# A change to a kernel

A Trainium2 kernel in raw Bass. Each change is traced through the code before it is run; then its result is given, and at the end why.

## The inputs

From the reference program:

~~~python
D_MODEL = 1024
BATCH = 1
SEQ = 512
DEPTH = 2
D_MIX = D_MODEL
D_A = D_MIX // 2
N_HEADS_A = 8
HEAD_DIM_A = D_A // N_HEADS_A
CHUNK = 128
D_B = D_MIX - D_A
N_GROUPS_B = 8
HYENA_ORDER = 2
N_PROJ_B = HYENA_ORDER + 1
SHORT_K = 3
IN_COLS = 2 * D_A + N_PROJ_B * D_B
FILTER_EMB = 33
FILTER_BANDS = (FILTER_EMB - 1) // 2
FILTER_WIDTH = 64
FILTER_OUT_SCALE = 0.1
DECAY_TARGET = 1e-2
FAST_DECAY_PCT = 0.3
SLOW_DECAY_PCT = 1.5
MAX_DECAY = math.log(DECAY_TARGET) / FAST_DECAY_PCT
MIN_DECAY = math.log(DECAY_TARGET) / SLOW_DECAY_PCT
D_FF = 2816
HALF_STEP = 0.5
RMS_EPS = 1e-6
LN_EPS = 1e-5
kernel_name = 'hybrid_gmlp_hyena_macaron_encoder'
_drawn_inputs = setup_inputs
def setup_inputs(seed: int = 0) -> dict:
    key = jax.random.key(seed)
    ks = iter(jax.random.split(key, 40))
    def nrm(shape, scale):
        return jax.random.normal(next(ks), shape, jnp.float32) * scale
    def gain(shape):
        return 1.0 + nrm(shape, 0.05)
    L = DEPTH
    return {
        'x': nrm((BATCH, SEQ, D_MODEL), 1.0),
        'ffn1_pre_g': gain((L, D_MODEL)),
        'ffn1_w_gate': nrm((L, D_MODEL, D_FF), D_MODEL ** -0.5),
        'ffn1_w_up': nrm((L, D_MODEL, D_FF), D_MODEL ** -0.5),
        'ffn1_w_down': nrm((L, D_FF, D_MODEL), D_FF ** -0.5),
        'ffn1_post_g': gain((L, D_MODEL)),
        'mix_pre_g': gain((L, D_MODEL)),
        'mix_w_in': nrm((L, D_MODEL, IN_COLS), D_MODEL ** -0.5),
        'gmlp_ln_g': gain((L, D_A)),
        'gmlp_ln_b': nrm((L, D_A), 0.02),
        'gmlp_w_s': nrm((L, N_HEADS_A, CHUNK, CHUNK), CHUNK ** -0.5),
        'gmlp_b_s': gain((L, N_HEADS_A, CHUNK)),
        'hy_conv_w': nrm((L, SHORT_K, N_PROJ_B * D_B), SHORT_K ** -0.5),
        'hy_conv_b': nrm((L, N_PROJ_B * D_B), 0.02),
        'hy_filt_w1': nrm((L, FILTER_EMB, FILTER_WIDTH), FILTER_EMB ** -0.5),
        'hy_filt_b1': nrm((L, FILTER_WIDTH), 0.1),
        'hy_filt_w2': nrm((L, FILTER_WIDTH, FILTER_WIDTH), FILTER_WIDTH ** -0.5),
        'hy_filt_b2': nrm((L, FILTER_WIDTH), 0.1),
        'hy_filt_w3': nrm((L, FILTER_WIDTH, FILTER_WIDTH), FILTER_WIDTH ** -0.5),
        'hy_filt_b3': nrm((L, FILTER_WIDTH), 0.1),
        'hy_filt_freq': gain((L, FILTER_WIDTH)),
        'hy_filt_w_out': nrm((L, FILTER_WIDTH, HYENA_ORDER * 2 * D_B), FILTER_OUT_SCALE * FILTER_WIDTH ** -0.5),
        'hy_skip': nrm((L, HYENA_ORDER, D_B), 0.5),
        'mix_w_out': nrm((L, D_MIX, D_MODEL), D_MIX ** -0.5),
        'mix_post_g': gain((L, D_MODEL)),
        'ffn2_pre_g': gain((L, D_MODEL)),
        'ffn2_w_gate': nrm((L, D_MODEL, D_FF), D_MODEL ** -0.5),
        'ffn2_w_up': nrm((L, D_MODEL, D_FF), D_MODEL ** -0.5),
        'ffn2_w_down': nrm((L, D_FF, D_MODEL), D_FF ** -0.5),
        'ffn2_post_g': gain((L, D_MODEL)),
    }
def setup_inputs(seed=0):
    import zlib
    import numpy as np
    out = dict(_drawn_inputs(seed))
    spreads = {}
    factors = {'gmlp_ln_b': 4.33}
    for name, (base, spread) in spreads.items():
        noise = np.random.default_rng([zlib.crc32(name.encode()), seed]).standard_normal(out[name].shape)
        drawn = base * np.exp(spread * noise) if base else spread * noise
        out[name] = __import__('jax').numpy.asarray(drawn.astype(out[name].dtype))
    for name, factor in factors.items():
        out[name] = (out[name] * factor).astype(out[name].dtype)
    return out
~~~

## The kernel

This version passes the check below. Parts that the changes do not touch are left out, as marked.

~~~python
from contextlib import ExitStack
import numpy as np
import concourse.bass as bass
from concourse import mybir
F32 = mybir.dt.float32
F32R = mybir.dt.float32r
I32 = mybir.dt.int32
ALU = mybir.AluOpType
ACT = mybir.ActivationFunctionType
P = 128
SEQ = 512
D_MODEL = 1024
D_FF = 2816
D_B = 512
HEADS = 8
HEAD_DIM = 64
DEPTH = 2
FILTER_EMB = 33
RMS_EPS = 1e-6
LN_EPS = 1e-5
KT = D_MODEL // P
FT = D_FF // P
NT = SEQ // P
HALF_SEQ = SEQ // 2
BLOCK = 1024
UP_BLOCKS = 2 * FT
DOWN_BLOCKS = FT // 2
FFN_BLOCKS = UP_BLOCKS + 2 * DOWN_BLOCKS
MIX_BLOCKS = 40
LAYER_BLOCKS = 2 * FFN_BLOCKS + MIX_BLOCKS
FFN_AT = (0, FFN_BLOCKS + MIX_BLOCKS)
MIX_AT = FFN_BLOCKS
RING = 4
AHEAD = 2
assert LAYER_BLOCKS % RING == 0 and UP_BLOCKS % RING == 0 and DOWN_BLOCKS == 11
PRE = (0, 16, 32)
CONV_W = 48
CONV_B = 84
FILT_B = 96
PARAMS = 100
PK_WS = 0
PK_LNG = 1024
PK_LNB = 1536
PK_BS = 2048
PK_W = 2560
PK_Z = 2944
PK_SKIP = 3456
PACK = 3968
ROUND = 1.5 * 2.0 ** 23
PI_BELOW = 3.1415925
TWO_PI = 6.283185307179586
MIX_STEPS = (
# ... lines 53 to 67 left out
BANK_SET = {"z": 0, "v": 4, "filter_sum0": 0, "u": 4, "filter_diff0": 0, "fold0": 0, "gmlp": 4,
# ... lines 69 to 72 left out
RESULTS = sum(s[3] for s in MIX_STEPS)
SIGNALLED = {"v": 3, "filter_sum": 4, "filter_diff": 4, "gmlp": 4, "inverse": 3}
STAGED = {"z": 1, "g1": 1, "g2": 1, "u": 1, "v": 4, "filter_sum": 4, "filter_diff": 4, "fold": 4,
          "kernel_cos": 2, "kernel_sin": 2, "forward_low": 4, "forward_high": 4, "inverse": 4}
VECTOR_LINKS = 173
def bank_set(kind, n):
    return BANK_SET[kind if kind in BANK_SET else f"{kind}{n}"]
def build_encoder(nc, blocks, xt, params, pack, filt_out, skip1, decay, squares, out):
    base = (nc.sbuf_base + 31) // 32 * 32
    place = [base]
    def sb(name, shape, dt=F32, at=None):
        size = 4 * int(np.prod(shape[1:]))
        if at is None:
# ... lines 86 to 89 left out
    h_hi = sb("h_hi", [P, KT, SEQ], F32R)
    h_lo = sb("h_lo", [P, KT, SEQ], F32R)
# ... lines 92 to 94 left out
    raw = sb("raw_blocks", [P, RING, BLOCK])
    w_hi = sb("block_hi", [P, RING, BLOCK], F32R)
    w_lo = sb("block_lo", [P, RING, BLOCK], F32R)
# ... lines 98 to 112 left out
    scale_b = sb("rms_scale", [P, SEQ])
    T = [sb(f"work{i}", [P, SEQ]) for i in range(4)]
    hid = sb("square_sum_or_filter_hidden", [P, SEQ])
    wo = sb("filter_out_weights", [P, D_B])
    ident = sb("identity", [P, P])
    ones = sb("ones", [P, P])
    par = sb("layer_params", [P, PARAMS])
# ... lines 120 to 126 left out
    with ExitStack() as ctx:
        bank = [ctx.enter_context(nc.psum_tensor(f"bank{i}", [P, SEQ], F32)) for i in range(8)]
        def sem(name):
            return ctx.enter_context(nc.semaphore(name))
        landed = [sem(f"block_landed{i}") for i in range(RING)]
        x_loaded = sem("x_loaded")
        tables_loaded = sem("tables_loaded")
        params_loaded = sem("params_loaded")
        pack_loaded = sem("pack_loaded")
# ... lines 136 to 139 left out
        block_hi = sem("block_hi_ready")
        block_split = sem("block_split")
        block_used = sem("block_used")
        x_ready = sem("x_updated")
        h_hi_ready = sem("h_hi_ready")
        h_ready = sem("h_split")
        square_ready = sem("square_ready")
        summed = sem("squares_summed")
        cols_ready = sem("mean_square_columns")
        diag_ready = sem("scale_diagonal")
        scale_ready = sem("scale_broadcast")
        par_ready = sem("params_scaled")
        bank_scaled = sem("gate_up_scaled")
        silu_ready = sem("silu_ready")
        hidden_ready = sem("hidden_ready")
# ... lines 155 to 157 left out
        chain = sem("vector_step")
# ... lines 159 to 180 left out
        def n_block(l, k):
            return l * LAYER_BLOCKS + k
        def n_landed(l, k):
            return (l * (LAYER_BLOCKS // RING) + (k // RING) + 1) * 16
        def n_tile(l, s, k):
            return l * 24 + (8 * s + k)
        def n_updated(l, s, k):
            return l * 24 + (8 * s + k + 1)
        def n_columns(l, s, post):
            return l * 6 + (2 * s + post + 1)
        def n_summed(l, s, post, k):
            return l * 42 + (7 * (2 * s + post) + k + 1)
        def n_square(l, s, post, k):
            return l * 48 + (16 * s + 8 * post + k)
        def n_norm(l, s, post):
            return l * 6 + (2 * s + post)
        def n_hidden(l, part, f):
            return l * (2 * FT) + (FT * part + f)
# ... lines 199 to 206 left out
        def n_read(l, e, i):
            return l * RESULTS + (base_of[e] + i)
        def n_staged(l, e, i):
            return l * staged_of[-1] + (staged_of[e] + i)
        def wait_block(eng, l, k):
            eng.wait_ge(block_used, n_block(l, k + 1) + RING)
# ... lines 213 to 220 left out
        def n_y_done(l, s, half, d):
            return l * 18 + (6 * s + 3 * half + d)
        def last_down(s, half):
            if s == 1:
                return MIX_AT + 35 + 4 * half
            return FFN_AT[s // 2] + UP_BLOCKS + (half + 1) * DOWN_BLOCKS - 1
# ... lines 227 to 234 left out
            return None
        @block.sync
        def _(sp):
            with sp.Fori(0, DEPTH * LAYER_BLOCKS // RING) as r:
                for j in range(RING):
                    sp.wait_ge(block_split, r * RING + (j + 1))
                    sp.dma_start(raw[:, j], blocks[r * RING + j]).then_inc(landed[j], 16)
            for k in range(KT):
                sp.wait_ge(x_ready, n_updated(DEPTH - 1, 2, k + 1))
                sp.dma_start(out[:, k], x[:, k]).then_inc(stored, 16)
            sp.wait_ge(stored, 16 * KT)
        @block.gpsimd
        def _(pool):
            pool.sem_inc(summed, 1)
            pool.dma_start(x[:, 0:4], xt[:, 0:4]).then_inc(x_loaded, 16)
            pool.dma_start(x[:, 4:8], xt[:, 4:8]).then_inc(x_loaded, 16)
            pool.dma_start(ident[:], squares[0]).then_inc(tables_loaded, 16)
            pool.dma_start(ones[:], squares[1]).then_inc(tables_loaded, 16)
            def sum_squares(l, s, post):
                pool.wait_ge(cols_ready, n_columns(l, s, post))
                for k in range(1, KT):
                    pool.wait_ge(square_ready, n_square(l, s, post, k + 1))
                    first = T[2][:] if k == 1 else hid[:]
                    if k > 1:
                        pool.wait_ge(summed, n_summed(l, s, post, k - 1))
                    nc.gpsimd.tensor_tensor(hid[:], first, T[2 + k % 2][:], ALU.add).then_inc(summed, 1)
            with pool.Fori(0, DEPTH) as l:
                pool.wait_ge(x_ready, n_updated(l, 0, 0))
                pool.sem_inc(load_go, 1)
                pool.dma_start(par[:], params[l]).then_inc(params_loaded, 16)
                sum_squares(l, 0, 0)
                sum_squares(l, 0, 1)
                wait_block(pool, l, last_down(0, 1))
                pool.sem_inc(load_go, 1)
                pool.dma_start(pk[:], pack[l]).then_inc(pack_loaded, 16)
                pool.dma_start(wo[:], filt_out[l * 2]).then_inc(filt_loaded, 16)
                sum_squares(l, 1, 0)
                pool.wait_ge(x_ready, n_updated(l, 0, 8))
                pool.sem_inc(load_go, 1)
                pool.dma_start(decay_sb[:], decay).then_inc(decay_loaded, 16)
                pool.wait_ge(pack_loaded, (l + 1) * 16)
                for t in range(NT):
                    pool.wait_ge(ln_centred, l * NT + (t + 1))
                    nc.gpsimd.tensor_tensor(v[:, t], v[:, t], pk[:, PK_LNG:PK_LNG + 512], ALU.mult)\
                        .then_inc(ln_chain, 1)
                    pool.wait_ge(ln_chain, l * NT + (t + 1))
                    nc.gpsimd.tensor_tensor(v[:, t], v[:, t], pk[:, PK_LNB:PK_LNB + 512], ALU.add)\
                        .then_inc(ln_ready, 1)
                e = MIX_STEPS.index(("filter_diff", 0, (), 4))
                wait_result(pool, l, e, 4)
                pool.sem_inc(load_go, 1)
                pool.dma_start(wo[:], filt_out[l * 2 + 1]).then_inc(filt_loaded, 16)
                e = MIX_STEPS.index(("g2", 3, (23,), 1))
                pool.wait_ge(result_read, n_read(l, e, 1))
                pool.sem_inc(load_go, 1)
                pool.dma_start(scale_b[0:1, :], skip1[l]).then_inc(skip_loaded, 16)
                sum_squares(l, 1, 1)
                sum_squares(l, 2, 0)
                sum_squares(l, 2, 1)
        @block.scalar
        def _(act):
            def split_hi(l, k, slot=None):
                slot = k % RING if slot is None else slot
                act.wait_ge(landed[slot], n_landed(l, k))
                act.wait_ge(block_used, n_block(l, k + 1))
                nc.scalar.activation(w_hi[:, slot], raw[:, slot], ACT.Copy).then_inc(block_hi, 1)
            def square_tile(l, s, post, k, src):
                act.wait_ge(summed, n_summed(l, s, post, max(k - 2, 1) if k >= 2 else 0))
                nc.scalar.activation(T[2 + k % 2][:], src, ACT.Square).then_inc(square_ready, 1)
            def before(l, s):
                for k in range(KT):
                    if s:
                        act.wait_ge(x_ready, n_updated(l, s - 1, k + 1))
                    nc.scalar.activation(h_hi[:, k], x[:, k], ACT.Copy,
                                         scale=par[:, PRE[s] + k:PRE[s] + k + 1]).then_inc(h_hi_ready, 1)
                    square_tile(l, s, 0, k, x[:, k])
            def after_half(l, s, half):
                for d in range(4):
                    k = 4 * half + d
                    if d < 3:
                        act.wait_ge(y_done, n_y_done(l, s, half, d + 1))
                    else:
                        wait_block(act, l, last_down(s, half))
                    if half == 0:
                        nc.scalar.activation(y[:, d], bank[4 + d][:], ACT.Copy)
                    square_tile(l, s, 1, k, bank[4 + d][:])
            def hidden(l, part, f):
                act.wait_ge(bank_scaled, n_hidden(l, part, f) * 2 + 1)
                nc.scalar.activation(T[1][:], T[0][:], ACT.Silu).then_inc(silu_ready, 1)
                act.wait_ge(hidden_ready, n_hidden(l, part, f) + 1)
                nc.scalar.activation(a_hi[:, f], T[3][:], ACT.Copy).then_inc(hidden_hi, 1)
            def ffn(l, part):
                k0 = FFN_AT[part]
                s = 2 * part
                for f in (0, 1):
                    split_hi(l, k0 + 2 * f + AHEAD)
                    split_hi(l, k0 + 2 * f + 1 + AHEAD)
                    hidden(l, part, f)
                with act.Fori(0, UP_BLOCKS // RING - 1) as i:
                    for f in (2, 3):
                        for b in (0, 1):
                            j = k0 + 2 * f + b + AHEAD
                            act.wait_ge(landed[j % RING],
                                        (l * (LAYER_BLOCKS // RING) + i + (j // RING + 1)) * 16)
                            act.wait_ge(block_used, l * LAYER_BLOCKS + i * RING + (j + 1))
                            nc.scalar.activation(w_hi[:, j % RING], raw[:, j % RING], ACT.Copy)\
                                .then_inc(block_hi, 1)
                        n = l * (2 * FT) + i * 2 + (FT * part + f)
                        act.wait_ge(bank_scaled, n * 2 + 1)
                        nc.scalar.activation(T[1][:], T[0][:], ACT.Silu).then_inc(silu_ready, 1)
                        act.wait_ge(hidden_ready, n + 1)
                        nc.scalar.activation(a_hi[:, i * 2 + f], T[3][:], ACT.Copy).then_inc(hidden_hi, 1)
                for half in (0, 1):
                    down(l, s, k0 + UP_BLOCKS + half * DOWN_BLOCKS, half)
            def down(l, s, k1, half):
                split_hi(l, k1 + AHEAD)
                with act.Fori(0, 2) as i:
                    for b in range(RING):
                        j = k1 + 1 + b + AHEAD
                        act.wait_ge(landed[j % RING],
                                    (l * (LAYER_BLOCKS // RING) + i + (j // RING + 1)) * 16)
                        act.wait_ge(block_used, l * LAYER_BLOCKS + i * RING + (j + 1))
                        nc.scalar.activation(w_hi[:, j % RING], raw[:, j % RING], ACT.Copy)\
                            .then_inc(block_hi, 1)
                for b in (9, 10):
                    if k1 + b + AHEAD < LAYER_BLOCKS:
                        split_hi(l, k1 + b + AHEAD)
                after_half(l, s, half)
            def mix_step(l, e):
                kind, n, blks, _ = MIX_STEPS[e]
# ... lines 365 to 422 left out
                elif kind == "cat_a":
                    for c in range(4):
                        act.wait_ge(gmlp_ready, l * 4 + (c + 1))
                        nc.scalar.activation(h_hi[:, c], u[:, c], ACT.Copy).then_inc(cat_hi, 1)
            def middle_tap(l, e, kind, n):
                c = n + {"z": 0, "g1": 4, "g2": 8}[kind]
                dst = {"z": zg2, "g1": g1, "g2": zg2}[kind]
                act.wait_ge(result_read, n_read(l, e, 1))
                nc.scalar.activation(dst[:, n], T[n % 2][:], ACT.Identity,
                                     bias=par[:, CONV_B + c:CONV_B + c + 1],
                                     scale=par[:, CONV_W + 12 + c:CONV_W + 13 + c]).then_inc(staged, 1)
            def cat_yb(l, c):
                act.wait_ge(gated, l * 4 + (c + 1))
                nc.scalar.activation(h_hi[:, 4 + c], T[c % 2][:], ACT.Copy).then_inc(cat_hi, 1)
            act.wait_ge(x_loaded, 32)
            with act.Fori(0, DEPTH) as l:
                act.wait_ge(params_loaded, (l + 1) * 16)
                act.wait_ge(x_ready, n_updated(l, 0, 0))
                split_hi(l, 0)
                split_hi(l, 1)
                before(l, 0)
                ffn(l, 0)
                before(l, 1)
                for e in range(len(MIX_STEPS)):
                    mix_step(l, e)
                for k in range(34, 40):
                    split_hi(l, MIX_AT + k + AHEAD)
                    if k == 35:
                        after_half(l, 1, 0)
                after_half(l, 1, 1)
                before(l, 2)
                ffn(l, 1)
        @block.vector
        def _(vec):
            links = [0]
            def link(l, ins):
                links[0] += 1
                ins.then_inc(chain, 1)
                vec.wait_ge(chain, l * VECTOR_LINKS + links[0])
            def split_lo(l, k, slot=None):
                slot = k % RING
                vec.wait_ge(block_hi, n_block(l, k + 1))
                nc.vector.tensor_tensor(w_lo[:, slot], raw[:, slot], w_hi[:, slot], ALU.subtract)\
                    .then_inc(block_split, 1)
            def h_low(l, s, k):
                vec.wait_ge(h_hi_ready, n_tile(l, s, k + 1))
                nc.vector.scalar_tensor_tensor(h_lo[:, k], x[:, k], par[:, PRE[s] + k:PRE[s] + k + 1],
                                               h_hi[:, k], ALU.mult, ALU.subtract).then_inc(h_ready, 1)
            def inverse_root(l, dst):
                guess = dst.bitcast(I32)
                link(l, nc.vector.tensor_scalar(guess, mean_sq[:].bitcast(I32), 1, None,
                                                ALU.logical_shift_right))
                link(l, nc.vector.tensor_scalar(guess, guess, -1, 0x5F3759DF, ALU.mult, ALU.add))
                for _ in range(3):
                    link(l, nc.vector.tensor_tensor(newton[:], dst, dst, ALU.mult))
                    link(l, nc.vector.scalar_tensor_tensor(newton[:], newton[:], -0.5, mean_sq[:],
                                                           ALU.mult, ALU.mult))
                    link(l, nc.vector.scalar_tensor_tensor(dst, newton[:], 1.5, dst, ALU.add, ALU.mult))
            def scale_columns(l, s, post):
                src = bank[2 if post else 4]
                vec.wait_ge(cols_ready, n_columns(l, s, post) + 1)
                link(l, nc.vector.tensor_scalar(mean_sq[:], src[:, 0:NT], 1.0 / D_MODEL, RMS_EPS,
                                                ALU.mult, ALU.add))
                inverse_root(l, rcol[:])
                nc.vector.tensor_tensor(
                    T[0][:].rearrange("p (t j) -> p t j", t=NT),
                    ident[:].unsqueeze(1).broadcast_to([P, NT, P]),
                    rcol[:].unsqueeze(2).broadcast_to([P, NT, P]), ALU.mult).then_inc(diag_ready, 1)
            def scale_tile(l, s, post):
                vec.wait_ge(scale_ready, n_norm(l, s, post) + 1)
                link(l, nc.vector.tensor_copy(scale_b[:], bank[3 if post else 5][:]))
            def update(l, s):
                scale_columns(l, s, 1)
                scale_tile(l, s, 1)
                for k in range(KT):
                    src = y[:, k] if k < 4 else bank[k][:]
                    g = PRE[s] + 8 + k
                    link(l, nc.vector.scalar_tensor_tensor(T[k % 2][:], src, par[:, g:g + 1], scale_b[:],
                                                           ALU.mult, ALU.mult))
                    nc.vector.tensor_tensor(x[:, k], x[:, k], T[k % 2][:], ALU.add).then_inc(x_ready, 1)
                    if s < 2 and k:
                        h_low(l, s + 1, k - 1)
                if s < 2:
                    h_low(l, s + 1, KT - 1)
            def gate(l, part, n, f, used_at):
                vec.wait_ge(block_used, used_at)
                nc.vector.tensor_tensor(T[0][:], bank[2 * (f % 2)][:], scale_b[:], ALU.mult)\
                    .then_inc(bank_scaled, 1)
            def hidden(l, part, n, f, f_at, used_at):
                vec.wait_ge(block_used, used_at)
                nc.vector.tensor_tensor(T[2][:], bank[2 * (f % 2) + 1][:], scale_b[:], ALU.mult)\
                    .then_inc(bank_scaled, 1)
                vec.wait_ge(silu_ready, n + 1)
                vec.wait_ge(bank_scaled, n * 2 + 2)
                nc.vector.tensor_tensor(T[3][:], T[1][:], T[2][:], ALU.mult).then_inc(hidden_ready, 1)
                vec.wait_ge(hidden_hi, n + 1)
                nc.vector.tensor_tensor(a_lo[:, f_at], T[3][:], a_hi[:, f_at], ALU.subtract)\
                    .then_inc(hidden_split, 1)
            def ffn(l, part):
                k0 = FFN_AT[part]
                s = 2 * part
                split_lo(l, k0 + 2)
                scale_columns(l, s, 0)
                split_lo(l, k0 + 3)
                scale_tile(l, s, 0)
                at = lambda b: n_block(l, k0 + b + 1) + RING
                gate(l, part, n_hidden(l, part, 0), 0, at(0))
                hidden(l, part, n_hidden(l, part, 0), 0, 0, at(1))
                split_lo(l, k0 + 4)
                gate(l, part, n_hidden(l, part, 1), 1, at(2))
                split_lo(l, k0 + 5)
                hidden(l, part, n_hidden(l, part, 1), 1, 1, at(3))
                with vec.Fori(0, UP_BLOCKS // RING - 1) as i:
                    for f in (2, 3):
                        n = l * (2 * FT) + i * 2 + (FT * part + f)
                        for b in (0, 1):
                            j = k0 + 2 * f + b + AHEAD
                            vec.wait_ge(block_hi, l * LAYER_BLOCKS + i * RING + (j + 1))
                            nc.vector.tensor_tensor(w_lo[:, j % RING], raw[:, j % RING], w_hi[:, j % RING],
                                                    ALU.subtract).then_inc(block_split, 1)
                            done = l * LAYER_BLOCKS + i * RING + (k0 + 2 * f + b + 1 + RING)
                            if b == 0:
                                gate(l, part, n, f, done)
                            else:
                                hidden(l, part, n, f, i * 2 + f, done)
                for half in (0, 1):
                    k1 = k0 + UP_BLOCKS + half * DOWN_BLOCKS
                    split_lo(l, k1 + AHEAD)
                    with vec.Fori(0, 2) as i:
                        for b in range(RING):
                            j = k1 + 1 + b + AHEAD
                            vec.wait_ge(block_hi, l * LAYER_BLOCKS + i * RING + (j + 1))
                            nc.vector.tensor_tensor(w_lo[:, j % RING], raw[:, j % RING], w_hi[:, j % RING],
                                                    ALU.subtract).then_inc(block_split, 1)
                    for b in (9, 10):
                        if k1 + b + AHEAD < LAYER_BLOCKS:
                            split_lo(l, k1 + b + AHEAD)
                update(l, s)
            def mlp_argument(l, m):
                vec.wait_ge(mlp_done, l * 3 + (m + 1))
# ... lines 563 to 569 left out
                if m == 2:
                    vec.wait_ge(mlp_sin, l * 3 + 3)
                    nc.vector.memset(hid[HEAD_DIM:P, 0:1], 0.0).then_inc(hid_ready, 1)
            def mix_step(l, e):
                kind, n, blks, _ = MIX_STEPS[e]
# ... lines 575 to 698 left out
            def projection(l, e, kind, n, src):
                c = n + {"z": 0, "g1": 4, "g2": 8}[kind]
                dst = {"z": zg2, "g1": g1, "g2": zg2}[kind]
                wait_result(vec, l, e, 1)
                nc.vector.tensor_tensor(T[n % 2][:], src[:], scale_b[:], ALU.mult).then_inc(result_read, 1)
                vec.wait_ge(staged, n_staged(l, e, 1))
                link(l, nc.vector.scalar_tensor_tensor(
# ... lines 706 to 709 left out
                    dst[:, n, 0:SEQ - 1], ALU.mult, ALU.add))
            nc.vector.sem_inc(block_split, RING)
            nc.vector.sem_inc(x_ready, 1)
            vec.wait_ge(x_loaded, 32)
            vec.wait_ge(tables_loaded, 32)
            with vec.Fori(0, DEPTH) as l:
                vec.wait_ge(params_loaded, (l + 1) * 16)
                for s in (0, 2):
                    g = PRE[s] + 8
                    link(l, nc.vector.tensor_scalar(par[:, g:g + 8], par[:, g:g + 8], 0.5, None, ALU.mult))
                split_lo(l, 0)
                split_lo(l, 1)
                for k in range(KT):
                    h_low(l, 0, k)
                ffn(l, 0)
                for e in range(len(MIX_STEPS)):
                    mix_step(l, e)
# ... lines 727 to 732 left out
        def _(pe):
            def three(dst, w, m, start, stop):
                nc.tensor.matmul(dst, w[0], m[0], start=start, stop=False)
                nc.tensor.matmul(dst, w[0], m[1], start=False, stop=False)
                return nc.tensor.matmul(dst, w[1], m[0], start=False, stop=stop)
            def w_part(slot, a, b):
                return w_hi[:, slot, a:b], w_lo[:, slot, a:b]
            def h_part(k, a=0, b=SEQ):
                return h_hi[:, k, a:b], h_lo[:, k, a:b]
            def have_block(l, k):
                pe.wait_ge(block_split, n_block(l, k + 1) + RING)
            def column_tile(l, k, dst, first_of=None):
                have_block(l, k)
                slot = k % RING
                for t in range(KT):
                    if first_of is not None:
                        pe.wait_ge(h_ready, n_tile(l, first_of, t + 1))
                    ins = three(dst, w_part(slot, t * P, (t + 1) * P), h_part(t), t == 0, t == KT - 1)
                return ins
            def columns(l, s, post):
                pe.wait_ge(summed, n_summed(l, s, post, 7))
                dst = bank[2 if post else 4]
                for t in range(NT):
                    ins = nc.tensor.matmul(dst[:, t:t + 1], hid[:, t * P:(t + 1) * P], ones[:, 0:1],
                                           start=True, stop=True)
                ins.then_inc(cols_ready, 1)
            def spread(l, s, post):
                pe.wait_ge(diag_ready, n_norm(l, s, post) + 1)
                nc.tensor.matmul(bank[3 if post else 5][:], ones[:], T[0][:], start=True, stop=True)\
                    .then_inc(scale_ready, 1)
            def used(ins):
                ins.then_inc(block_used, 1)
            def ffn(l, part):
                k0 = FFN_AT[part]
                s = 2 * part
                for b in range(RING):
                    used(column_tile(l, k0 + b, bank[b][:], s if b == 0 else None))
                    if b == 1:
                        columns(l, s, 0)
                    if b == 2:
                        spread(l, s, 0)
                with pe.Fori(0, UP_BLOCKS // RING - 1) as i:
                    for b in range(RING):
                        f, up = b // 2, b % 2
                        pe.wait_ge(bank_scaled, l * (4 * FT) + i * 4 + (2 * FT * part + b + 1))
                        pe.wait_ge(block_split, l * LAYER_BLOCKS + i * RING + (k0 + RING + b + 1 + RING))
                        slot = (k0 + b) % RING
                        dst = bank[2 * f + up][:]
                        for t in range(KT):
                            ins = three(dst, w_part(slot, t * P, (t + 1) * P), h_part(t), t == 0, t == KT - 1)
                        used(ins)
                for half in (0, 1):
                    k1 = k0 + UP_BLOCKS + half * DOWN_BLOCKS
                    down_block(l, s, k1, 0, half, True, False, hidden_pair, n_hidden(l, part, 2))
                    with pe.Fori(0, 2) as i:
                        for b in range(RING):
                            j = k1 + 1 + b
                            pe.wait_ge(block_split, l * LAYER_BLOCKS + i * RING + (j + 1 + RING))
                            if half == 0:
                                pe.wait_ge(hidden_split, l * (2 * FT) + i * (2 * RING) + (FT * part + 2 * b + 4))
                            for d in range(4):
                                for t in range(2):
                                    f_at = i * (2 * RING) + (2 * b + 2 + t)
                                    ins = three(bank[4 + d][:],
                                                w_part(j % RING, t * 512 + d * P, t * 512 + (d + 1) * P),
                                                (a_hi[:, f_at], a_lo[:, f_at]), False, False)
                            used(ins)
                    down_block(l, s, k1 + 9, 9, half, False, False, hidden_pair, n_hidden(l, part, 20))
                    down_block(l, s, k1 + 10, 10, half, False, True, hidden_pair, n_hidden(l, part, 22))
                columns(l, s, 1)
                spread(l, s, 1)
            def hidden_pair(f):
                return a_hi[:, f], a_lo[:, f]
# ... lines 806 to 819 left out
            def mix_step(l, e):
# ... lines 821 to 823 left out
                def free(b):
                    prev = last_in_bank(e, b)
                    if prev is not None:
                        pe.wait_ge(result_read, l * RESULTS + (prev + 1))
                if kind in ("z", "u", "g1", "g2"):
                    free(first + n)
                    ins = column_tile(l, MIX_AT + blks[0], bank[first + n][:],
                                      1 if kind == "z" and n == 0 else None)
                    used(ins)
                    if kind == "z" and n == 1:
                        columns(l, 1, 0)
                    if kind == "z" and n == 2:
                        spread(l, 1, 0)
                elif kind == "v":
                    for j, k in enumerate(blks):
                        have_block(l, MIX_AT + k)
# ... lines 840 to 981 left out
def kernel(**inputs):
# ... lines 983 to 985 left out
    L = DEPTH
# ... lines 987 to 991 left out
    def row_blocks(w):
        n = w.shape[0] // (2 * P)
        return w.reshape(n, 2, P, 512).transpose(0, 2, 1, 3).reshape(n, P, BLOCK)
    blocks = np.empty((L, LAYER_BLOCKS, P, BLOCK), np.float32)
    for l in range(L):
        for part in (0, 1):
            k0 = part * (FFN_BLOCKS + MIX_BLOCKS)
# ... lines 999 to 1017 left out
        first, second = row_blocks(w[:, 0:512]), row_blocks(w[:, 512:1024])
        mix[30:32], mix[34:36], mix[36:40] = first[0:2], first[2:4], second
    params = np.empty((L, PARAMS, P), np.float32)
    for l in range(L):
# ... lines 1022 to 1025 left out
        params[l, CONV_B:CONV_B + 12] = a["hy_conv_b"][l].reshape(12, P)
        for i, name in enumerate(("b1", "b2", "b3", "freq")):
            params[l, FILT_B + i] = np.tile(a["hy_filt_" + name][l], 2)
    pack = np.zeros((L, P, PACK), np.float32)
    filt_out = np.empty((L, 2, P, D_B), np.float32)
    for l in range(L):
        pack[l, :, PK_WS:PK_WS + 1024] = a["gmlp_w_s"][l].transpose(2, 0, 1).reshape(P, HEADS * P)
# ... lines 1033 to 1044 left out
        filt_out[l] = w.transpose(1, 2, 0, 3).reshape(2, P, D_B)
    x_t = a["x"][0].T.reshape(KT, P, SEQ).transpose(1, 0, 2)
    arrays = {
        "blocks": blocks.reshape(L * LAYER_BLOCKS, P, BLOCK),
        "x_in": x_t,
        "params": params.transpose(0, 2, 1),
        "pack": pack,
# ... lines 1052 to 1058 left out
    args = [nc.dram_tensor(k, w.shape, F32, kind="ExternalInput").ap() for k, w in arrays.items()]
    out = nc.dram_tensor("out_t", (P, KT, SEQ), F32, kind="ExternalOutput").ap()
# ... lines 1061 to 1065 left out
~~~

## The check

Each version is built for the chip and then run in the instruction-level simulator with its race detector on. The run must end, and the outputs must be finite and agree with the reference within bounds. A version can fail by a data race, a semaphore race, a deadlock, NaN or inf, wrong values, a read of memory that it has not written, or a refusal by the build. The simulator fills memory that was never written with NaN and refuses most reads of bytes that still belong to an earlier tile.

## Change 1, to the kernel above

~~~diff
--- before.py
+++ after.py
@@ -31,13 +31,15 @@
 FFN_AT = (0, FFN_BLOCKS + MIX_BLOCKS)
 MIX_AT = FFN_BLOCKS
 RING = 4
-AHEAD = 2
+AHEAD = 3
+PADDING = RING
 assert LAYER_BLOCKS % RING == 0 and UP_BLOCKS % RING == 0 and DOWN_BLOCKS == 11
 PRE = (0, 16, 32)
 CONV_W = 48
 CONV_B = 84
 FILT_B = 96
-PARAMS = 100
+NEXT_PRE = 100
+PARAMS = 108
 PK_WS = 0
 PK_LNG = 1024
 PK_LNB = 1536
@@ -74,7 +76,7 @@
 SIGNALLED = {"v": 3, "filter_sum": 4, "filter_diff": 4, "gmlp": 4, "inverse": 3}
 STAGED = {"z": 1, "g1": 1, "g2": 1, "u": 1, "v": 4, "filter_sum": 4, "filter_diff": 4, "fold": 4,
           "kernel_cos": 2, "kernel_sin": 2, "forward_low": 4, "forward_high": 4, "inverse": 4}
-VECTOR_LINKS = 173
+VECTOR_LINKS = 170
 def bank_set(kind, n):
     return BANK_SET[kind if kind in BANK_SET else f"{kind}{n}"]
 def build_encoder(nc, blocks, xt, params, pack, filt_out, skip1, decay, squares, out):
@@ -129,7 +131,7 @@
         def sem(name):
             return ctx.enter_context(nc.semaphore(name))
         landed = [sem(f"block_landed{i}") for i in range(RING)]
-        x_loaded = sem("x_loaded")
+        x_loaded = [sem(f"x_loaded{i}") for i in range(4)]
         tables_loaded = sem("tables_loaded")
         params_loaded = sem("params_loaded")
         pack_loaded = sem("pack_loaded")
@@ -148,7 +150,8 @@
         cols_ready = sem("mean_square_columns")
         diag_ready = sem("scale_diagonal")
         scale_ready = sem("scale_broadcast")
-        par_ready = sem("params_scaled")
+        scale_twin = sem("scale_broadcast_twin")
+        scale_copied = sem("scale_in_sbuf")
         bank_scaled = sem("gate_up_scaled")
         silu_ready = sem("silu_ready")
         hidden_ready = sem("hidden_ready")
@@ -189,7 +192,7 @@
         def n_columns(l, s, post):
             return l * 6 + (2 * s + post + 1)
         def n_summed(l, s, post, k):
-            return l * 42 + (7 * (2 * s + post) + k + 1)
+            return l * 36 + (6 * (2 * s + post) + k + 1)
         def n_square(l, s, post, k):
             return l * 48 + (16 * s + 8 * post + k)
         def n_norm(l, s, post):
@@ -235,7 +238,7 @@
             return None
         @block.sync
         def _(sp):
-            with sp.Fori(0, DEPTH * LAYER_BLOCKS // RING) as r:
+            with sp.Fori(0, (DEPTH * LAYER_BLOCKS + PADDING) // RING) as r:
                 for j in range(RING):
                     sp.wait_ge(block_split, r * RING + (j + 1))
                     sp.dma_start(raw[:, j], blocks[r * RING + j]).then_inc(landed[j], 16)
@@ -246,23 +249,27 @@
         @block.gpsimd
         def _(pool):
             pool.sem_inc(summed, 1)
-            pool.dma_start(x[:, 0:4], xt[:, 0:4]).then_inc(x_loaded, 16)
-            pool.dma_start(x[:, 4:8], xt[:, 4:8]).then_inc(x_loaded, 16)
+            pool.dma_start(par[:], params[0]).then_inc(params_loaded, 16)
             pool.dma_start(ident[:], squares[0]).then_inc(tables_loaded, 16)
             pool.dma_start(ones[:], squares[1]).then_inc(tables_loaded, 16)
             def sum_squares(l, s, post):
                 pool.wait_ge(cols_ready, n_columns(l, s, post))
-                for k in range(1, KT):
+                for k in range(1, KT - 1):
                     pool.wait_ge(square_ready, n_square(l, s, post, k + 1))
                     first = T[2][:] if k == 1 else hid[:]
                     if k > 1:
                         pool.wait_ge(summed, n_summed(l, s, post, k - 1))
                     nc.gpsimd.tensor_tensor(hid[:], first, T[2 + k % 2][:], ALU.add).then_inc(summed, 1)
+            for k in range(1, KT - 1):
+                pool.wait_ge(square_ready, k + 1)
+                if k > 1:
+                    pool.wait_ge(summed, k)
+                nc.gpsimd.tensor_tensor(hid[:], T[2][:] if k == 1 else hid[:], T[2 + k % 2][:], ALU.add)\
+                    .then_inc(summed, 1)
             with pool.Fori(0, DEPTH) as l:
-                pool.wait_ge(x_ready, n_updated(l, 0, 0))
+                pool.wait_ge(h_ready, n_tile(l, 0, 8))
                 pool.sem_inc(load_go, 1)
                 pool.dma_start(par[:], params[l]).then_inc(params_loaded, 16)
-                sum_squares(l, 0, 0)
                 sum_squares(l, 0, 1)
                 wait_block(pool, l, last_down(0, 1))
                 pool.sem_inc(load_go, 1)
@@ -291,6 +298,7 @@
                 sum_squares(l, 1, 1)
                 sum_squares(l, 2, 0)
                 sum_squares(l, 2, 1)
+                sum_squares(l + 1, 0, 0)
         @block.scalar
         def _(act):
             def split_hi(l, k, slot=None):
@@ -299,15 +307,20 @@
                 act.wait_ge(block_used, n_block(l, k + 1))
                 nc.scalar.activation(w_hi[:, slot], raw[:, slot], ACT.Copy).then_inc(block_hi, 1)
             def square_tile(l, s, post, k, src):
-                act.wait_ge(summed, n_summed(l, s, post, max(k - 2, 1) if k >= 2 else 0))
+                if k < 2:
+                    act.wait_ge(cols_ready, n_columns(l, s, post))
+                else:
+                    act.wait_ge(summed, n_summed(l, s, post, max(k - 2, 1)))
                 nc.scalar.activation(T[2 + k % 2][:], src, ACT.Square).then_inc(square_ready, 1)
-            def before(l, s):
+            def before(l, s, gain):
+                after = (l, s + 1) if s < 2 else (l + 1, 0)
+                act.wait_ge(scale_twin, l * 3 + (s + 1))
+                nc.scalar.activation(scale_b[:], bank[1][:], ACT.Copy).then_inc(scale_copied, 1)
                 for k in range(KT):
-                    if s:
-                        act.wait_ge(x_ready, n_updated(l, s - 1, k + 1))
+                    act.wait_ge(x_ready, n_updated(l, s, k + 1))
                     nc.scalar.activation(h_hi[:, k], x[:, k], ACT.Copy,
-                                         scale=par[:, PRE[s] + k:PRE[s] + k + 1]).then_inc(h_hi_ready, 1)
-                    square_tile(l, s, 0, k, x[:, k])
+                                         scale=par[:, gain + k:gain + k + 1]).then_inc(h_hi_ready, 1)
+                    square_tile(*after, 0, k, x[:, k])
             def after_half(l, s, half):
                 for d in range(4):
                     k = 4 * half + d
@@ -357,8 +370,7 @@
                         nc.scalar.activation(w_hi[:, j % RING], raw[:, j % RING], ACT.Copy)\
                             .then_inc(block_hi, 1)
                 for b in (9, 10):
-                    if k1 + b + AHEAD < LAYER_BLOCKS:
-                        split_hi(l, k1 + b + AHEAD)
+                    split_hi(l, k1 + b + AHEAD)
                 after_half(l, s, half)
             def mix_step(l, e):
                 kind, n, blks, _ = MIX_STEPS[e]
@@ -434,15 +446,23 @@
             def cat_yb(l, c):
                 act.wait_ge(gated, l * 4 + (c + 1))
                 nc.scalar.activation(h_hi[:, 4 + c], T[c % 2][:], ACT.Copy).then_inc(cat_hi, 1)
-            act.wait_ge(x_loaded, 32)
+            for i in range(4):
+                act.dma_start(x[:, 2 * i:2 * i + 2], xt[:, 2 * i:2 * i + 2]).then_inc(x_loaded[i], 16)
+            act.wait_ge(params_loaded, 16)
+            for k in range(KT):
+                if k in (0, 1, 2):
+                    act.wait_ge(landed[k], 16)
+                    nc.scalar.activation(w_hi[:, k], raw[:, k], ACT.Copy).then_inc(block_hi, 1)
+                if k % 2 == 0:
+                    act.wait_ge(x_loaded[k // 2], 16)
+                nc.scalar.activation(h_hi[:, k], x[:, k], ACT.Copy, scale=par[:, k:k + 1]).then_inc(h_hi_ready, 1)
+                if k >= 2:
+                    act.wait_ge(summed, max(k - 2, 1) + 1)
+                nc.scalar.activation(T[2 + k % 2][:], x[:, k], ACT.Square).then_inc(square_ready, 1)
             with act.Fori(0, DEPTH) as l:
-                act.wait_ge(params_loaded, (l + 1) * 16)
-                act.wait_ge(x_ready, n_updated(l, 0, 0))
-                split_hi(l, 0)
-                split_hi(l, 1)
-                before(l, 0)
                 ffn(l, 0)
-                before(l, 1)
+                act.wait_ge(params_loaded, (l + 2) * 16)
+                before(l, 0, PRE[1])
                 for e in range(len(MIX_STEPS)):
                     mix_step(l, e)
                 for k in range(34, 40):
@@ -450,8 +470,9 @@
                     if k == 35:
                         after_half(l, 1, 0)
                 after_half(l, 1, 1)
-                before(l, 2)
+                before(l, 1, PRE[2])
                 ffn(l, 1)
+                before(l, 2, NEXT_PRE)
         @block.vector
         def _(vec):
             links = [0]
@@ -464,9 +485,9 @@
                 vec.wait_ge(block_hi, n_block(l, k + 1))
                 nc.vector.tensor_tensor(w_lo[:, slot], raw[:, slot], w_hi[:, slot], ALU.subtract)\
                     .then_inc(block_split, 1)
-            def h_low(l, s, k):
-                vec.wait_ge(h_hi_ready, n_tile(l, s, k + 1))
-                nc.vector.scalar_tensor_tensor(h_lo[:, k], x[:, k], par[:, PRE[s] + k:PRE[s] + k + 1],
+            def h_low(n, k, gain):
+                vec.wait_ge(h_hi_ready, n)
+                nc.vector.scalar_tensor_tensor(h_lo[:, k], x[:, k], par[:, gain + k:gain + k + 1],
                                                h_hi[:, k], ALU.mult, ALU.subtract).then_inc(h_ready, 1)
             def inverse_root(l, dst):
                 guess = dst.bitcast(I32)
@@ -493,17 +514,19 @@
                 link(l, nc.vector.tensor_copy(scale_b[:], bank[3 if post else 5][:]))
             def update(l, s):
                 scale_columns(l, s, 1)
-                scale_tile(l, s, 1)
+                vec.wait_ge(scale_twin, l * 3 + (s + 1))
+                gain = (PRE[1], PRE[2], NEXT_PRE)[s]
                 for k in range(KT):
-                    src = y[:, k] if k < 4 else bank[k][:]
+                    if k == 4:
+                        vec.wait_ge(scale_copied, l * 3 + (s + 1))
+                    src, scale = (y[:, k], bank[3][:]) if k < 4 else (bank[k][:], scale_b[:])
                     g = PRE[s] + 8 + k
-                    link(l, nc.vector.scalar_tensor_tensor(T[k % 2][:], src, par[:, g:g + 1], scale_b[:],
+                    link(l, nc.vector.scalar_tensor_tensor(T[k % 2][:], src, par[:, g:g + 1], scale,
                                                            ALU.mult, ALU.mult))
                     nc.vector.tensor_tensor(x[:, k], x[:, k], T[k % 2][:], ALU.add).then_inc(x_ready, 1)
-                    if s < 2 and k:
-                        h_low(l, s + 1, k - 1)
-                if s < 2:
-                    h_low(l, s + 1, KT - 1)
+                    if k:
+                        h_low(n_tile(l, s + 1, k), k - 1, gain)
+                h_low(n_tile(l, s + 1, KT), KT - 1, gain)
             def gate(l, part, n, f, used_at):
                 vec.wait_ge(block_used, used_at)
                 nc.vector.tensor_tensor(T[0][:], bank[2 * (f % 2)][:], scale_b[:], ALU.mult)\
@@ -521,16 +544,16 @@
             def ffn(l, part):
                 k0 = FFN_AT[part]
                 s = 2 * part
-                split_lo(l, k0 + 2)
+                split_lo(l, k0 + 3)
                 scale_columns(l, s, 0)
-                split_lo(l, k0 + 3)
+                split_lo(l, k0 + 4)
                 scale_tile(l, s, 0)
                 at = lambda b: n_block(l, k0 + b + 1) + RING
                 gate(l, part, n_hidden(l, part, 0), 0, at(0))
                 hidden(l, part, n_hidden(l, part, 0), 0, 0, at(1))
-                split_lo(l, k0 + 4)
+                split_lo(l, k0 + 5)
                 gate(l, part, n_hidden(l, part, 1), 1, at(2))
-                split_lo(l, k0 + 5)
+                split_lo(l, k0 + 6)
                 hidden(l, part, n_hidden(l, part, 1), 1, 1, at(3))
                 with vec.Fori(0, UP_BLOCKS // RING - 1) as i:
                     for f in (2, 3):
@@ -545,6 +568,10 @@
                                 gate(l, part, n, f, done)
                             else:
                                 hidden(l, part, n, f, i * 2 + f, done)
+                if part == 0:
+                    vec.wait_ge(params_loaded, (l + 2) * 16)
+                    for g in (PRE[0] + 8, PRE[2] + 8):
+                        link(l, nc.vector.tensor_scalar(par[:, g:g + 8], par[:, g:g + 8], 0.5, None, ALU.mult))
                 for half in (0, 1):
                     k1 = k0 + UP_BLOCKS + half * DOWN_BLOCKS
                     split_lo(l, k1 + AHEAD)
@@ -555,8 +582,7 @@
                             nc.vector.tensor_tensor(w_lo[:, j % RING], raw[:, j % RING], w_hi[:, j % RING],
                                                     ALU.subtract).then_inc(block_split, 1)
                     for b in (9, 10):
-                        if k1 + b + AHEAD < LAYER_BLOCKS:
-                            split_lo(l, k1 + b + AHEAD)
+                        split_lo(l, k1 + b + AHEAD)
                 update(l, s)
             def mlp_argument(l, m):
                 vec.wait_ge(mlp_done, l * 3 + (m + 1))
@@ -710,17 +736,14 @@
                     dst[:, n, 0:SEQ - 1], ALU.mult, ALU.add))
             nc.vector.sem_inc(block_split, RING)
             nc.vector.sem_inc(x_ready, 1)
-            vec.wait_ge(x_loaded, 32)
             vec.wait_ge(tables_loaded, 32)
+            for k in range(KT):
+                if k in (0, 1, 2):
+                    vec.wait_ge(block_hi, k + 1)
+                    nc.vector.tensor_tensor(w_lo[:, k], raw[:, k], w_hi[:, k], ALU.subtract)\
+                        .then_inc(block_split, 1)
+                h_low(k + 1, k, 0)
             with vec.Fori(0, DEPTH) as l:
-                vec.wait_ge(params_loaded, (l + 1) * 16)
-                for s in (0, 2):
-                    g = PRE[s] + 8
-                    link(l, nc.vector.tensor_scalar(par[:, g:g + 8], par[:, g:g + 8], 0.5, None, ALU.mult))
-                split_lo(l, 0)
-                split_lo(l, 1)
-                for k in range(KT):
-                    h_low(l, 0, k)
                 ffn(l, 0)
                 for e in range(len(MIX_STEPS)):
                     mix_step(l, e)
@@ -741,36 +764,48 @@
                 return h_hi[:, k, a:b], h_lo[:, k, a:b]
             def have_block(l, k):
                 pe.wait_ge(block_split, n_block(l, k + 1) + RING)
-            def column_tile(l, k, dst, first_of=None):
+            def first_tiles(l, s, k, dsts):
+                for j in range(3):
+                    have_block(l, k + j)
+                for t in range(KT):
+                    pe.wait_ge(h_ready, n_tile(l, s, t + 1))
+                    for j, dst in enumerate(dsts):
+                        ins = three(dst, w_part((k + j) % RING, t * P, (t + 1) * P), h_part(t), t == 0, t == KT - 1)
+                        if t == KT - 1:
+                            used(ins)
+            def column_tile(l, k, dst, spread_of=None):
                 have_block(l, k)
                 slot = k % RING
                 for t in range(KT):
-                    if first_of is not None:
-                        pe.wait_ge(h_ready, n_tile(l, first_of, t + 1))
                     ins = three(dst, w_part(slot, t * P, (t + 1) * P), h_part(t), t == 0, t == KT - 1)
+                    if t == 5 and spread_of is not None:
+                        spread(l, spread_of, 0)
                 return ins
             def columns(l, s, post):
-                pe.wait_ge(summed, n_summed(l, s, post, 7))
+                pe.wait_ge(summed, n_summed(l, s, post, 6))
+                pe.wait_ge(square_ready, n_square(l, s, post, KT))
                 dst = bank[2 if post else 4]
                 for t in range(NT):
-                    ins = nc.tensor.matmul(dst[:, t:t + 1], hid[:, t * P:(t + 1) * P], ones[:, 0:1],
-                                           start=True, stop=True)
+                    nc.tensor.matmul(dst[:, t:t + 1], hid[:, t * P:(t + 1) * P], ones[:, 0:1],
+                                     start=True, stop=False)
+                    ins = nc.tensor.matmul(dst[:, t:t + 1], T[3][:, t * P:(t + 1) * P], ones[:, 0:1],
+                                           start=False, stop=True)
                 ins.then_inc(cols_ready, 1)
             def spread(l, s, post):
                 pe.wait_ge(diag_ready, n_norm(l, s, post) + 1)
                 nc.tensor.matmul(bank[3 if post else 5][:], ones[:], T[0][:], start=True, stop=True)\
                     .then_inc(scale_ready, 1)
+                if post:
+                    nc.tensor.matmul(bank[1][:], ones[:], T[0][:], start=True, stop=True)\
+                        .then_inc(scale_twin, 1)
             def used(ins):
                 ins.then_inc(block_used, 1)
             def ffn(l, part):
                 k0 = FFN_AT[part]
                 s = 2 * part
-                for b in range(RING):
-                    used(column_tile(l, k0 + b, bank[b][:], s if b == 0 else None))
-                    if b == 1:
-                        columns(l, s, 0)
-                    if b == 2:
-                        spread(l, s, 0)
+                first_tiles(l, s, k0, [bank[b][:] for b in range(3)])
+                columns(l, s, 0)
+                used(column_tile(l, k0 + 3, bank[3][:], s))
                 with pe.Fori(0, UP_BLOCKS // RING - 1) as i:
                     for b in range(RING):
                         f, up = b // 2, b % 2
@@ -826,14 +861,13 @@
                     if prev is not None:
                         pe.wait_ge(result_read, l * RESULTS + (prev + 1))
                 if kind in ("z", "u", "g1", "g2"):
+                    if kind == "z" and n < 3:
+                        if n == 0:
+                            first_tiles(l, 1, MIX_AT, [bank[b][:] for b in range(3)])
+                            columns(l, 1, 0)
+                        return
                     free(first + n)
-                    ins = column_tile(l, MIX_AT + blks[0], bank[first + n][:],
-                                      1 if kind == "z" and n == 0 else None)
-                    used(ins)
-                    if kind == "z" and n == 1:
-                        columns(l, 1, 0)
-                    if kind == "z" and n == 2:
-                        spread(l, 1, 0)
+                    used(column_tile(l, MIX_AT + blks[0], bank[first + n][:], 1 if kind == "z" else None))
                 elif kind == "v":
                     for j, k in enumerate(blks):
                         have_block(l, MIX_AT + k)
@@ -992,7 +1026,8 @@
     def row_blocks(w):
         n = w.shape[0] // (2 * P)
         return w.reshape(n, 2, P, 512).transpose(0, 2, 1, 3).reshape(n, P, BLOCK)
-    blocks = np.empty((L, LAYER_BLOCKS, P, BLOCK), np.float32)
+    stream = np.zeros((L * LAYER_BLOCKS + PADDING, P, BLOCK), np.float32)
+    blocks = stream[:L * LAYER_BLOCKS].reshape(L, LAYER_BLOCKS, P, BLOCK)
     for l in range(L):
         for part in (0, 1):
             k0 = part * (FFN_BLOCKS + MIX_BLOCKS)
@@ -1026,6 +1061,7 @@
         params[l, CONV_B:CONV_B + 12] = a["hy_conv_b"][l].reshape(12, P)
         for i, name in enumerate(("b1", "b2", "b3", "freq")):
             params[l, FILT_B + i] = np.tile(a["hy_filt_" + name][l], 2)
+        params[l, NEXT_PRE:NEXT_PRE + 8] = a["ffn1_pre_g"][min(l + 1, L - 1)].reshape(KT, P)
     pack = np.zeros((L, P, PACK), np.float32)
     filt_out = np.empty((L, 2, P, D_B), np.float32)
     for l in range(L):
@@ -1045,7 +1081,7 @@
         filt_out[l] = w.transpose(1, 2, 0, 3).reshape(2, P, D_B)
     x_t = a["x"][0].T.reshape(KT, P, SEQ).transpose(1, 0, 2)
     arrays = {
-        "blocks": blocks.reshape(L * LAYER_BLOCKS, P, BLOCK),
+        "blocks": stream,
         "x_in": x_t,
         "params": params.transpose(0, 2, 1),
         "pack": pack,
~~~

### Trace

1. Hunks in order.
- Constants: `AHEAD` 2→3, `PADDING = 4`, `NEXT_PRE = 100`, `PARAMS` 108, `VECTOR_LINKS` 170.
- Semaphores: `x_loaded` becomes four; `scale_twin` and `scale_copied` are added; `par_ready` goes. `n_summed` has 36 per layer.
- Sync: one more ring round.
- Pool: `par` loads early and again per layer, six adds per norm, a pre-loop sum, and a `sum_squares(l + 1, 0, 0)` tail.
- Scalar: new waits in `square_tile`; `before` copies bank 1 to `scale_b`; a prologue loads x and splits blocks 0..2.
- Vector: `update` reads bank 3, then `scale_b`; the halving moves; prologue.
- PE: `first_tiles`, spread inside `column_tile`, two-part `columns`, twin spread into bank 1.
- Host: padded `stream`, next layer's gain.

2. Ring with AHEAD 3. The up loop ends at i=9, f=3, b=1: j = k0+10+36 = k0+46. With k1 = k0+44, `down` splits k1+3 = k0+47, the loop 48..55, the tail 56, 57. Half 1 starts at k0+58 and ends at k0+68, which is MIX blocks 0..2. The mixer tail ends at 39+3 = 42, the second FFN's 0..2. No gap and no repeat. In layer 1 the tail reaches blocks 344..346. Sync runs (344+4)//4 = 87 rounds; at r=86, j=3 it waits for `block_split` 348 = 4+344, met by block 343. `stream` has 348 rows of zeros past 344, so the reads are in bounds and written.

3. Deadlock from the deeper ring? `split_hi` of block j needs `block_used` ≥ j+1, so block j-4 used. In FFN f=0, Scalar splits 3 (previous stream block) and 4 (block 0, used by `first_tiles`). Vector does `split_lo(k0 + 3)`, columns, `split_lo(k0 + 4)`, `scale_tile`. PE needs block 3 split before the spread at t=5, and it already is. For f=2 Scalar splits 7 and 8; 8 needs block 4 used, and PE's block 4 needs its split, already done, and `bank_scaled` ≥ 1, from gate 0. For f=3, block 10 needs block 6, which needs the third `bank_scaled`, from gate 1. The middle trips repeat this shift. No cycle.

4. Mixer tail: k=34 splits 37 (needs 33 used), k=35 splits 38 (needs 34) before `after_half(l, 1, 0)`, which waits for block 35. Nothing in half 1 is needed for those. Vector's matching lines and most of `mix_step` are left out. What prints shows PE needing MIX 3 before the z spread, and a step-wise split at +3 would supply it in z0.

5. `summed`: initial 1, adds k=1..6. `n_summed(l,s,post,6)` = base+7, equal to the next norm's k=0 value. T[2] and T[3] reuse: square k=4 waits for add 2, k=7 for add 5. Square 7 stays in T[3], unadded. `columns` waits for `summed` 6 and `square_ready` 8, then sums hid and T[3]. Is square 0 or 1 of the next norm early? It waits for `cols_ready` at `n_columns`, the previous columns' completion. The initial increment behind this offset is not printed, but the retained Vector wait for 2 implies it.

6. Accumulation in `columns`: each column starts with start=True on hid, then start=False on T[3]. The Trainium skill's PSUM page says a start clears the bank's bits, not data, so the following column's start leaves finished columns intact, and each second matmul adds onto its own just-set bits. Operands are fp32 in SBUF, output 1 column.

7. `square_ready` per layer: (0,1),(1,0),(1,1),(2,0),(2,1),(next 0,0) = 48. With 8 from the prologue, `n_square(1,0,0,1)` = 49 is layer 0's 41st square. That is 8+41 = 49, the first of the tail norm. Matches. Pool's prologue waits k+1 and k equal `n_square` and `n_summed` at zero.

8. `h_ready`: 8 plus 24 per layer. `n_tile(1,0,8)` = 32 = 8+24. Is `par` overwritten while read? Pool waits for that value; every `h_low` and each earlier Vector `par` read precede it, and Scalar's scale reads are ordered through `h_hi_ready`. Before layer 0's reload the prologue readers are covered by 8. Consumers afterwards wait (l+2)*16 = 32, 48: Scalar before `before(l, 0, ...)`, Vector before halving. Each reload is fresh, so each gain is halved once. s=1's gain at 24..31 stays whole.

9. Chain count: three post `scale_tile` links vanish, two halvings are replaced by two under `part == 0`. 173-3 = 170. Closed.

10. Twin spread. PE writes bank 3, then bank 1, from T[0]. Who last read bank 1? In FFN, f=20's `hidden`, covered by PE's `hidden_split` waits. For s=1 the readers lie in unprinted steps; the output projection consumes the gated results, but the last bank-1 wait itself is unseen. Vector's first T[0] rewrite waits for `scale_twin`, after both matmuls. PE matmuls complete in order.

11. Does PE overwrite bank 1 under Scalar's copy? `first_tiles` waits for `h_ready` of tile 0, which comes from `h_low`, from `h_hi_ready`, incremented by a Scalar instruction after the copy. The Trainium skill's PSUM page gives ScalarE strict FIFO. The same chain via Vector covers bank 2. Bank 3 is read for k<4 and rewritten only after `h_ready` 8. Banks 4 and 5 are rewritten by `columns` and the spread, also after all eight tiles, so update's bank 4..7 reads are over. Scalar reads bank 1 while Vector reads bank 3: different banks.

12. `scale_b`: Scalar writes after `scale_twin`, which follows all gate reads through `hidden_split`. Vector reads it from k=4 after `scale_copied`; counts l*3+s+1 fit three per layer. Operands in `update`: y with bank 3, bank k with `scale_b`, one PSUM tensor each.

13. Mixer start: z0..z2 use banks 0..2 without `free`; update's tiles gate them. After z3, v uses banks 4 up. Could PE reach bank 5 before `scale_tile` reads it? v needs block 4 split; a step-wise order puts that in z1. Vector's z step is left out, so this stays an unseen line, not a finding. The early `return` still issued the three `used` increments.

14. Prologue: x is read by Scalar after its own `x_loaded[i]`; Vector follows through `h_hi_ready`. `par` is loaded before. `block_hi` waits 1..3 and `landed` 16 match offset zero. Blocks 4 and up load only after splits, so no increments mix. x_ready: `n_updated(l,s,k+1)` = 1+8s+k+1, right.

15. Host: the slice of contiguous zeros reshapes as a view, so fills reach `stream`. Column 100..107 is filled for both layers. Last `before(1, 2, NEXT_PRE)` yields unused finite tiles; x is only read during the store. SBUF grows 32 bytes; the full total cannot be formed.

16. Weighing: no certain or possible fault is found on printed lines. The riskiest new access is Scalar's read of bank 1 before `first_tiles` rewrites it, closed by `pe.wait_ge(h_ready, n_tile(l, s, t + 1))`. Remaining doubt is in the hidden mixer steps at depth 3 and banks 1 and 5 there. The forecast is a pass.

Verdict before the run: it passes the check (chance of passing: 82 in 100).

### Result

The version passed the check.

## Why change 1 passed

A near version failed with a data race:

~~~text
PsumBankConflict: PSUM bank conflict (core 0): Activation READ(bank3) and the earlier DVE READ(bank3) both use PSUM bank 3, partitions 0-31, and nothing orders them: the earlier instruction is DVE instruction #195 and engine Activation is only synchronized with DVE instructions through #194.
[cut]
~~~

From that version to this one:

~~~diff
--- before.py
+++ after.py
@@ -151,4 +151,5 @@
         diag_ready = sem("scale_diagonal")
         scale_ready = sem("scale_broadcast")
+        scale_twin = sem("scale_broadcast_twin")
         scale_copied = sem("scale_in_sbuf")
         bank_scaled = sem("gate_up_scaled")
@@ -314,6 +315,6 @@
             def before(l, s, gain):
                 after = (l, s + 1) if s < 2 else (l + 1, 0)
-                act.wait_ge(scale_ready, n_norm(l, s, 1) + 1)
-                nc.scalar.activation(scale_b[:], bank[3][:], ACT.Copy).then_inc(scale_copied, 1)
+                act.wait_ge(scale_twin, l * 3 + (s + 1))
+                nc.scalar.activation(scale_b[:], bank[1][:], ACT.Copy).then_inc(scale_copied, 1)
                 for k in range(KT):
                     act.wait_ge(x_ready, n_updated(l, s, k + 1))
@@ -514,5 +515,5 @@
             def update(l, s):
                 scale_columns(l, s, 1)
-                vec.wait_ge(scale_ready, n_norm(l, s, 1) + 1)
+                vec.wait_ge(scale_twin, l * 3 + (s + 1))
                 gain = (PRE[1], PRE[2], NEXT_PRE)[s]
                 for k in range(KT):
@@ -795,4 +796,7 @@
                 nc.tensor.matmul(bank[3 if post else 5][:], ones[:], T[0][:], start=True, stop=True)\
                     .then_inc(scale_ready, 1)
+                if post:
+                    nc.tensor.matmul(bank[1][:], ones[:], T[0][:], start=True, stop=True)\
+                        .then_inc(scale_twin, 1)
             def used(ins):
                 ins.then_inc(block_used, 1)
~~~

The easiest place to break is the start of `before` and `update`, where Scalar and Vector both take the broadcast scale from PSUM at once. Scalar runs `nc.scalar.activation(scale_b[:], bank[1][:], ACT.Copy)` while Vector, for k < 4, reads `(y[:, k], bank[3][:])`. Nothing orders the copy against Vector's reads for k = 0 and 1; from k = 2 the reads follow it through `h_low`'s wait for `h_hi_ready`. The unordered reads are safe because `spread` writes the scale twice when `post` is set, the second time with `nc.tensor.matmul(bank[1][:], ones[:], T[0][:], ...)`.

In the near version both engines waited for the same `scale_ready` and read bank 3. The message names that pair of reads, on partitions 0-31. DVE #195 is likely the first `scalar_tensor_tensor` of `update`, and #194 likely the instruction that raises `diag_ready`.

The deciding rule is in the message and in the Trainium skill's PSUM page: two engines on one bank and quadrant collide, reads against reads included. The page adds that colliding reads on trn2 mostly return wrong data.

Both engines now wait for `scale_twin`, raised by the later matmul. Matmuls complete in order, so both copies are finished and Vector may overwrite T[0]. From k = 4 Vector reads `scale_b` after `scale_copied`. PE rewrites bank 1 only after `h_ready` for tile 0, which follows the Scalar copy through `h_hi_ready`. This version on a chip: not run.

The trace in hindsight. The forecast was right. Step 11 decided it: it pairs Scalar on bank 1 with Vector on bank 3 and closes PE's rewrite of bank 1 through `h_ready`. Step 10 gives the T[0] order. Step 16 ranked PE's rewrite as the riskiest point, while the near run shows the Scalar and Vector reads were the ones that failed.

One formula is wrong as written: step 14 drops the layer term, since `n_updated(l,s,k+1)` is 24l+8s+k+2. Its conclusion stands, because each layer raises `x_ready` 24 times. Steps 4 and 13 rest on the left-out mixer steps, and step 5 on an initial increment that is not printed. Step 10's cover for f = 20 rests partly on `down_block`: the printed `hidden_split` wait reaches only 18 in the layer's first part. The simulator result settles its own verdict on the depth-3 mixer order and on banks 1 and 5 there, and nothing about the chip.

To carry over. When a change lets Scalar read a PSUM result that Vector also reads, check that the two reads are ordered or lie in different banks or quadrants, since two unordered reads already collide. If a second copy is made, check that its reader waits for the later write, and that any engine that overwrites the source, as Vector does T[0], is ordered after the later write.
